# A change to a kernel

A Trainium2 kernel in raw Bass. Each change is traced through the code before it is run; then its result is given, and at the end why.

## The inputs

From the reference program:

~~~python
D_MODEL = 1024
BATCH = 1
SEQ = 512
DEPTH = 1
D_CONV = D_MODEL
CONV_A_WIDTH = 3
EXPAND = 2
D_INNER = EXPAND * D_MODEL
HEAD_DIM = 64
N_HEADS = D_INNER // HEAD_DIM
N_GROUPS = 4
D_STATE = 128
SSD_CONV_WIDTH = 4
CHUNK = 128
D_XBC = D_INNER + 2 * N_GROUPS * D_STATE
D_FF = 2816
FFN_CONV_WIDTH = 3
N_IN = 2 * D_MODEL + 3 * D_CONV + D_INNER + D_XBC + N_HEADS
EPS = 1e-5
DT_MIN = 1e-3
DT_MAX = 1e-1
HGRN_KDIM = 128
HGRN_VDIM = 128
HGRN_HEADS = D_MODEL // HGRN_KDIM
HGRN_WIDTH = HGRN_HEADS * HGRN_KDIM
GLA_CHUNK = 64
SG_CHUNK = 128
SG_GROUP_CH = 128
SG_GROUPS = D_MODEL // SG_GROUP_CH
SG_WIDTH = SG_GROUPS * SG_GROUP_CH
IN_SPLITS = (HGRN_WIDTH, HGRN_WIDTH, HGRN_WIDTH, HGRN_WIDTH, HGRN_WIDTH,
             SG_WIDTH, SG_WIDTH, SG_WIDTH, D_MODEL, D_MODEL)
IN_WIDTH = 5 * HGRN_WIDTH + 3 * SG_WIDTH + 2 * D_MODEL
RMS_EPS = 1e-6
LN_EPS = 1e-5
LB_FLOOR = 1e-20
_drawn_inputs = setup_inputs
def setup_inputs(seed=0):
    out = dict(first_inputs(seed))
    for name, value in second_inputs(seed + 1).items():
        if name != "x":
            out[name + "_2"] = value
    return out
def setup_inputs(seed=0):
    import zlib
    import numpy as np
    out = dict(_drawn_inputs(seed))
    spreads = {}
    factors = {'ssd_conv_b': 3.712,
     'd_skip': 7.921,
     'ssd_norm_w': 5.303,
     'norm_ffn_w': 3.828,
     'ffn_conv_b': 5.904,
     'gnorm_w_2': 4.373,
     'ln_w_2': 6.084,
     'ln_b_2': 30.778,
     'b_s_2': 2.825}
    for name, (base, spread) in spreads.items():
        noise = np.random.default_rng([zlib.crc32(name.encode()), seed]).standard_normal(out[name].shape)
        drawn = base * np.exp(spread * noise) if base else spread * noise
        out[name] = __import__('jax').numpy.asarray(drawn.astype(out[name].dtype))
    for name, factor in factors.items():
        out[name] = (out[name] * factor).astype(out[name].dtype)
    return out
~~~

## The kernel

This version passes the check below. Parts that the changes do not touch are left out, as marked.

~~~python
from contextlib import ExitStack
import numpy as np
import concourse.bass as bass
from concourse import mybir
P = 128
T = 512
D = 1024
KT = D // P
D_INNER = 2 * D
HEADS = 32
HEAD_DIM = 64
GROUPS = 4
D_STATE = 128
D_XBC = D_INNER + 2 * GROUPS * D_STATE
D_FF = 2816
FT = D_FF // P
NCH = T // P
# ... lines 18 to 20 left out
LB_FLOOR = 1e-20
RAW_RING = 4
HI_RING = 3
AHEAD = 2
ACCS = 3
LEVELS = (64, 32, 16, 8, 4)
BOTTOM = 4
LOG_SET = "natural_log_exp_and_others"
F32 = mybir.dt.float32
F32R = mybir.dt.float32r
U8 = mybir.dt.uint8
ALU = mybir.AluOpType
ACT = mybir.ActivationFunctionType
GATE_A, GATE_S, B_A, C_A, V_A, Z, XBC = np.cumsum([0, D, D, D, D, D, D_INNER]).tolist()
DT = XBC + D_XBC
Q2, FF2, FB2, I2, GA2, U2, V2, GB2, MA2, MB2 = (D * k for k in range(10))
PARAMS = [
    ("norm_mix_w", KT), ("conv_a_w", 3 * KT), ("ssd_conv_w", 4 * D_XBC // P), ("ssd_conv_b", D_XBC // P),
    ("dt_bias", 1), ("a_log", 1), ("d_skip", D_INNER // P), ("ssd_norm_w", D_INNER // P),
    ("norm_ffn_w", KT), ("ffn_conv_w", 3 * FT), ("ffn_conv_b", FT), ("final_norm_w", KT),
    ("norm_w_2", KT), ("lower_bounds_2", 2 * KT), ("gnorm_w_2", 1), ("ln_w_2", KT), ("ln_b_2", KT),
    ("final_norm_w_2", KT),
]
PCOL = dict(zip([n for n, _ in PARAMS], np.cumsum([0] + [c for _, c in PARAMS]).tolist()))
NPAR = sum(c for _, c in PARAMS)
SSD_ZONE = []
for _g in range(GROUPS):
    SSD_ZONE += [("ssd_b", _g), ("ssd_c", _g)]
# ... lines 49 to 55 stand in the diff
    out = []
    for g in range(GROUPS):
        if g >= 2:
            out += [("stat", g - 2)]
        out += [("b", g), ("cb", g)] + [("x", g, j) for j in range(4)] + [("state", g)]
    return {k: n for n, k in enumerate(out + [("stat", 2), ("stat", 3)])}
THIRD = third_uses()
def first_stream():
    keys = []
    for j in range(KT):
        keys += [("conv_c", j), ("conv_v", j), ("conv_b", j)]
    keys += [("dt", 0)]
    keys += [("gate_a", j) for j in range(KT)]
    keys += [("a_out", j) for j in range(KT)]
    keys += SSD_ZONE + S_OUT
    keys += [("o", j) for j in range(KT)]
    for j in range(FT):
        keys += [("up1", j), ("up3", j)]
    keys += [("down", j, part) for j in range(KT) for part in range(3)]
    return keys
BATCHES = [("vt", 0), ("vt", 1), ("it", 0)]
BATCH = {b: n for n, b in enumerate(BATCHES)}
PER_BATCH = 4
def batch_blocks(*batches):
    return [b + (m,) for b in batches for m in range(PER_BATCH)]
PROLOGUE = batch_blocks(*BATCHES[:2]) + [("f", 0), ("b", 0), ("q", 0)] + batch_blocks(BATCHES[2])
TURNED = 4
FILL = [
# ... lines 84 to 168 left out
def build(nc, x_in, wall, par_in, consts_in, masks_in, ws_in, bs_in, spill, running, decays, out):
    ctx = ExitStack()
    with ctx:
# ... lines 172 to 197 left out
        tok = fixed("tok", [P, 3, NCH, HEADS], F32)
        decay_b = fixed("decay_b", [P, HEADS, NCH], F32)
# ... lines 200 to 204 left out
        F = base[0] + (ring_at - base[0]) % 2048
        K = 1024
# ... lines 207 to 220 left out
        dtw = place("dtw", [HEADS, 8, T], F32, t0 + 22 * K)
        dsmall = place("dsmall", [HEADS, 2, NCH * HEADS], F32, t0 + 38 * K)
# ... lines 223 to 228 left out
        seg = [place(f"seg{k}", [P, T], F32, t0 + at * K) for k, at in enumerate((24, 26, 56, 58))]
        cexp = [place(f"cexp{k}", [P, T], F32, t0 + at * K) for k, at in enumerate((28, 30, 60, 62))]
        zs = place("zs", [P, 4, T], F32, t0 + 32 * K)
        gsum = place("gsum", [P, GROUPS, T], F32, t0 + 40 * K)
        rows_of = [place(f"rows{k}", [P, T], F32, at) for k, at in enumerate((acum_at, acum_at + 2 * K, F + 112 * K, F + 114 * K))]
# ... lines 234 to 309 left out
        n_sq, n_sum, n_stat, n_root, n_prod = (sem(f"norm_{k}") for k in "sq sum stat root prod".split())
# ... lines 311 to 313 left out
        d_ln, d_acum, d_exp, d_done, d_turned, d_tok = (
            sem(f"dt_{k}") for k in "ln acum exp done turned tok".split())
# ... lines 316 to 318 left out
        s_min, s_exp, s_mat, s_y, s_ytaken = (sem(f"ssd_{k}") for k in "min exp mat y ytaken".split())
# ... lines 320 to 328 left out
        m_done, sq_done, v_dev, v_normed, bs_done = (sem(f"ln_{k}") for k in "mean squares deviation normed bias".split())
# ... lines 330 to 383 left out
        def _(sp):
            def load_x(k):
                sp.dma_start(X[:, k:k + 1], x_in.rearrange("(k p) t -> p k t", p=P)[:, k:k + 1]).then_inc(s_x[k], 16)
            def load_half(n, half):
                ks = slice(half * KT // 2, (half + 1) * KT // 2)
# ... lines 389 to 411 left out
            for half, rows in enumerate((4, 2)):
                ts_ = slice(half * T // 2, half * T // 2 + T // 2)
# ... lines 414 to 418 left out
        def _(pe):
# ... lines 420 to 481 left out
            def last_block():
# ... lines 483 to 485 left out
                for half, acc in enumerate((bank(key), side[2])):
                    ts_ = slice(half * HALF, half * HALF + HALF)
# ... lines 488 to 495 left out
            def last_stat(half):
                ts_ = slice(half * HALF, half * HALF + HALF)
# ... lines 498 to 506 left out
            def batch(key, moving, ready=None):
# ... lines 508 to 512 left out
                for c in range(NCH):
                    cs = slice(c * P, (c + 1) * P)
# ... lines 515 to 518 left out
                    for a in range(2):
# ... lines 520 to 522 left out
                        for j, (x, w) in enumerate(((xh, wh), (xl, wh), (xh, wl))):
                            ins = pe.matmul(batch_bank(b, c)[:], x[:, k, cs], w[:, a], start=k == 0 and j == 0,
# ... lines 525 to 555 left out
            for k in range(KT):
                for x in U:
                    ins = pe.matmul(acc[0:2 * HEADS], w_high[:, n % HI_RING, k, 0:2 * HEADS], x[:, k], start=k == 0 and x is u_high,
# ... lines 559 to 563 left out
            for j in range(3):
                for c in range(NCH):
                    k = j * NCH + c
                    ins = pe.transpose(side[0][:, k * HEADS:(k + 1) * HEADS], dtw[:, j, c * P:(c + 1) * P],
                                 cst[0:HEADS, 0, 0:HEADS])
# ... lines 569 to 581 left out
            def products(g):
                pe.wait_ge(c_silu, 6 * g + 2)
                bank3 = third(("cb", g))
                for c in range(NCH):
                    cs = slice(c * P, (c + 1) * P)
                    ins = pe.matmul(bank3[:, cs], Bc[:, cs], Cc[g % 2][:, cs], start=True, stop=True)
# ... lines 588 to 597 left out
            def heads_y(g, j):
                if j < 2:
                    pe.wait_ge(st_taken, 2 * g + 2)
                else:
                    pe.wait_ge(s_ytaken, 4 * g + j - 1)
                pe.wait_ge(s_mat, 16 * g + 4 * j + 4)
                y = side[2 if j % 2 == 0 else 4]
                for c in range(NCH):
                    cs = slice(c * P, (c + 1) * P)
                    last = []
                    for state in (False, True)[:2 if c else 1]:
                        for e in range(2):
                            h = 2 * j + e
                            rows = slice(HEAD_DIM * e, HEAD_DIM * e + HEAD_DIM)
                            hs = slice(h * HEAD_DIM, (h + 1) * HEAD_DIM)
                            if state:
                                ins = pe.matmul(y[rows, cs], xdec[:, c - 1, hs], cexp[h % 4][:, cs], start=False, stop=True)
                            else:
                                ins = pe.matmul(y[rows, cs], xdt[:, c, hs], seg[h % 4][:, cs], start=True, stop=c == 0)
                            last = last[-1:] + [ins]
                for ins in last:
                    ins.then_inc(s_y, 1)
            def group_sum(g):
                if g < GROUPS - 1:
                    pe.wait_ge(q_low, g + 1)
                    pe.matmul(third(("stat", g))[:], ones_r[:], gsum_high[:], start=True, stop=False)
                    pe.matmul(third(("stat", g))[:], ones_r[:], gsum_low[:], start=False, stop=True).then_inc(s3_done, 1)
                else:
# ... lines 626 to 633 stand in the diff
                for j in {6: (0, 1), 7: (2, 3)}.get(i, ()):
                    turn_ssd(("x", g, j), Y[:, 4 * g + j], 6 * g + 2 + j)
                if i == 8:
                    new_states(g)
                if i == 20:
                    group_sum(g)
            for n, key in enumerate(SSD_ZONE):
                wblock(key, U)
                for g in range(GROUPS):
                    after(g, n - TEN * g)
            pair_blocks(("s_out", 0, 0), ("s_out", 1, 0), (y_high, y_low), y_split, 0, stop=False,
                        between=lambda: group_sum(GROUPS - 1))
            for key in S_OUT[2:]:
                half = key[2]
                wblock(key, (y_high, y_low), at=half * KT, start=half == 0, stop=half == 1,
                       ready=(y_split, KT) if key[1] == 0 else None)
            for j in range(KT):
                wblock(("o", j), (m_high, m_low), ready=None if j else (m_split, 0))
            pair_blocks(("up1", 0), ("up3", 0), U, s_split, KT * FFN_ROWS, between=lambda: stat(1))
            for j in range(1, FT):
                wblock(("up1", j), U)
                wblock(("up3", j), U)
            for j in range(KT):
                for part in range(3):
                    k0 = 0 if part < 2 else 3 * KT - FT
                    at = part * KT if part < 2 else FT - KT
                    wblock(("down", j, part), (f_high, f_low), k0=k0, first=k0, at=at, start=part == 0, stop=part == 2,
# ... lines 661 to 676 left out
            def level(h, n):
# ... lines 678 to 681 left out
                for c in range(NCH):
                    for e in range(2):
                        keys = slice(c * P + half * e, c * P + half * e + half)
                        other = e if n != 1 else 1 - e
                        to = slice(c * P + half * other, c * P + half * other + half)
                        at_half = 1 - other if n in CROSSED else other
                        where = slice(c * P + half * at_half, c * P + half * at_half + half)
# ... lines 689 to 700 left out
            def mix(j):
# ... lines 702 to 708 left out
                for n in range(NCH):
                    cs = slice(n * P, (n + 1) * P)
                    ins = pe.matmul(mix_bank(j)[:, cs], VG[:, j, cs], ws_t[:, j], start=True, stop=True)
                ins.then_inc(t_done if ("mix", j) in TURN else f4_done, 1)
            def output(h):
# ... lines 714 to 717 left out
                for c in range(NCH):
                    cs = slice(c * P, (c + 1) * P)
                    o = side[3][:, cs]
                    pe.matmul(o, values(h, c), att[:, cs], start=True, stop=False)
# ... lines 722 to 734 left out
            def step(h, q):
                for n in LEVELS_AT.get(q, ()):
# ... lines 737 to 778 left out
        def _(act):
# ... lines 780 to 791 left out
            def power(out, src, stat, scale, bias):
                act.wait_ge(n_stat, stat)
                link(act.activation(out[:], src, ACT.Ln, scale=scale, bias=bias))
                act.activation(out[:], out[:], ACT.Exp, scale=-0.5).then_inc(n_root, 1)
# ... lines 796 to 798 left out
            def high_row(k, weight, out):
                act.activation(out[:, k], X[:, k], ACT.Identity, scale=weight).then_inc(n_high, 1)
            def square(n, j, x, second=None):
# ... lines 802 to 805 left out
                if second is not None:
                    ins = act.activation(sq_b[:, j % 2], x, ACT.Square, scale=second)
# ... lines 808 to 814 left out
            def high_half(n, half):
                ks = slice(half * KT // 2, (half + 1) * KT // 2)
# ... lines 817 to 853 left out
                    ahead((name, j))
                    act.wait_ge(a_used, j - 1)
                    evac((name, j), stage[:, j % 2, c])
            ahead(("dt", 0))
            act.wait_ge(s_par, 16)
            wait_block(act, ("dt", 0))
            act.activation(dtw[:, 3], bank(("dt", 0))[0:HEADS], ACT.Identity,
                           bias=par[0:HEADS, PCOL["dt_bias"]:PCOL["dt_bias"] + 1]).then_inc(d_high, 1)
            wait_taken(act, ("dt", 0))
            link(act.activation(dtw[:, 4], dtw[:, 3], ACT.Abs))
            link(act.activation(dtw[:, 4], dtw[:, 4], ACT.Exp, scale=-1.0))
            act.activation(dtw[:, 4], dtw[:, 4], ACT.Ln, bias=1.0).then_inc(d_ln, 1)
            act.activation(dsmall[:, 0, 0:1], par[0:HEADS, PCOL["a_log"]:PCOL["a_log"] + 1], ACT.Exp).then_inc(d_ln, 1)
            act.wait_ge(d_acum, 1)
            act.activation(dtw[:, 2], dtw[:, 2], ACT.Exp).then_inc(d_exp, 1)
            act.activation(dsmall[:, 0, 4:8], dtw[:, 1, P - 1::P], ACT.Exp).then_inc(d_exp, 1)
            for j in range(KT):
                ahead(("gate_a", j))
                evac(("gate_a", j), M[:, j], ACT.Sigmoid)
            def bounds():
                act.wait_ge(lb_v, 1)
                act.activation(lbc[:, 1], lbc[:, 1], ACT.Exp).then_inc(lb_a, 1)
                act.wait_ge(lb_v, 2)
                act.activation(lbc[:, 1], lbc[:, 1], ACT.Ln).then_inc(lb_a, 1)
                act.activation(lbc[:, 2], lbc[:, 2], ACT.Ln).then_inc(lb_a, 1)
            act.preload_act_table_set(LOG_SET)
            for j in range(KT):
# ... lines 881 to 886 stand in the diff
                    act.preload_act_table_set(LOG_SET)
                    table[0] = LOG_SET
            def conv_place(g, e):
                return (Bc[:], Cc[g % 2][:])[e] if e < 2 else Y[:, 4 * g + e - 2]
            def conv_key(g, e):
                return (("ssd_b", g), ("ssd_c", g))[e] if e < 2 else ("ssd_x", 4 * g + e - 2)
            def first_tap(g, e):
                xt = g + (2 * KT if e == 0 else 2 * KT + GROUPS) if e < 2 else 4 * g + (e - 2)
                wait_block(act, conv_key(g, e))
                if e == 0 and g:
                    act.wait_ge(s3_done, THIRD[("cb", g - 1)] + 1)
                if e == 1 and g > 1:
                    act.wait_ge(s_mat, 16 * (g - 1))
                act.activation(conv_place(g, e), bank(conv_key(g, e))[:], ACT.Identity,
                               scale=pcol("ssd_conv_w", xt + 3 * (D_XBC // P)),
                               bias=pcol("ssd_conv_b", xt)).then_inc(c_tap, 1)
            def conv_silu(g, e):
                wait_taken(act, conv_key(g, e))
                act.activation(conv_place(g, e), conv_place(g, e), ACT.Silu).then_inc(c_silu, 1)
                table[0] = "silu"
            def head_exp(g, h):
                n = 8 * g + h
                roots_table()
# ... lines 910 to 917 stand in the diff
            def group_root(g):
                roots_table()
                wait_third(act, ("stat", g))
                act.activation(gsum[:, g], third_bank(("stat", g))[:], ACT.Ln, scale=1.0 / (D_INNER // GROUPS),
                               bias=eps[:, 0:1]).then_inc(s3_free, 1)
                act.wait_ge(s3_free, THIRD[("stat", g)] + 1)
                act.activation(gsum[:, g], gsum[:, g], ACT.Exp, scale=-0.5).then_inc(g_root, 1)
            def gate_z(g, j):
                if g:
                    if j:
                        act.wait_ge(g_sum, 3 * (g - 1) + j)
                    else:
                        act.wait_ge(y_gated, 4 * (g - 1) + 1)
                wait_block(act, ("ssd_z", 4 * g + j))
                ins = act.activation(zs[:, j], bank(("ssd_z", 4 * g + j))[:], ACT.Silu)
                give(ins, ("ssd_z", 4 * g + j))
                table[0] = "silu"
            def beside(g, i):
                if i == 5:
                    wait_third(act, ("b", g))
# ... lines 938 to 951 stand in the diff
                if i == 21:
                    group_root(g)
                if i in (8, 10):
                    gate_z(g, i - 8)
                    gate_z(g, i - 7)
            for n, key in enumerate(SSD_ZONE):
                ahead(key)
                own, e = n // TEN, n % TEN - 1
                if own < GROUPS and 0 <= e < 6:
                    first_tap(own, e)
                for g in range(GROUPS):
                    beside(g, n - TEN * g)
                if key[0] == "gate_s":
                    for j in {2: (0, 1), 4: (2, 3), 6: (4, 5), 7: (6,)}.get(key[1], ()):
                        if j == 0:
                            act.wait_ge(st_done, 2 * GROUPS)
                        if j == 4:
                            act.wait_ge(y_gated, 4 * GROUPS - 3)
# ... lines 970 to 976 stand in the diff
                    conv_silu(own, e - 1)
                    conv_silu(own, e)
            def cast_y(k):
                act.wait_ge(y_normed, k + 1)
                if k == 0:
                    act.wait_ge(s3_done, THIRD[("cb", GROUPS - 1)] + 1)
                    act.wait_ge(s_y, HEADS - 8)
                if k == 3:
                    act.wait_ge(s_y, HEADS)
                act.activation(y_high[:, k], Y[:, k], ACT.Copy).then_inc(y_cast, 1)
            for k in range(3):
                cast_y(k)
            group_square(GROUPS - 1, 3)
            for m, key in enumerate(S_OUT):
                if m == 1:
                    for k in range(8, 12):
                        cast_y(k)
                    group_root(GROUPS - 1)
                    for k in range(12, 16):
                        cast_y(k)
                ahead(key)
# ... lines 998 to 1004 stand in the diff
                ahead(("o", j))
                if j == 0:
                    act.preload_act_table_set(LOG_SET)
                else:
                    act.wait_ge(x_added, j)
                    high_row(j - 1, pcol("norm_ffn_w", j - 1), u_high)
                    square(1, j - 1, X[:, j - 1])
            act.wait_ge(x_added, KT)
            high_row(KT - 1, pcol("norm_ffn_w", KT - 1), u_high)
            square(1, KT - 1, X[:, KT - 1])
            for j in range(FT):
                ahead(("up1", j))
                if j == 0:
                    power(rs, side[0][:], 2, 1.0 / D, eps[:, 0:1])
                ahead(("up3", j))
                act.wait_ge(f_conv, j + 1)
                act.activation(h1_conv[:], h1_conv[:], ACT.Silu).then_inc(f_silu, 1)
            for j in range(KT):
                for part in range(3):
                    ahead(("down", j, part))
                if j == 0:
                    act.preload_act_table_set(LOG_SET)
                else:
                    act.wait_ge(x_added, KT + j)
                    high_row(j - 1, w_both[:, j - 1:j], u_high)
                    square(2, j - 1, X[:, j - 1], pcol("final_norm_w", j - 1))
            act.wait_ge(x_added, 2 * KT)
# ... lines 1032 to 1036 left out
            link(act.activation(rs[:], side[0][:], ACT.Ln, scale=1.0 / D, bias=eps[:, 0:1]))
            act.activation(rs_b[:], rs[:], ACT.Exp, scale=-1.0).then_inc(n_root, 1)
            link(act.activation(rs[:], rs[:], ACT.Exp, scale=-0.5))
            act.wait_ge(n_prod, 1)
            link(act.activation(rs_b[:], rs_b[:], ACT.Ln, scale=1.0 / D, bias=eps[:, 1:2]))
            act.activation(rs_b[:], rs_b[:], ACT.Exp, scale=-0.5).then_inc(n_root, 1)
            def columns_of(tile, b, c):
                return tile[:, 4 * b[1]:4 * b[1] + 4, c * P:(c + 1) * P]
            def evac_batch(b):
                for c in range(NCH):
# ... lines 1047 to 1051 left out
                    if b[0] == "vt":
                        ins = act.activation(columns_of(VG, b, c), src, ACT.Gelu_apprx_tanh, scale=r_tok[:, c:c + 1],
# ... lines 1054 to 1057 left out
            def v_square(c):
                act.wait_ge(m_done, 1)
                link(act.activation(squares.rearrange("p (k d) -> p k d", d=P), VG[:, :, c * P:(c + 1) * P], ACT.Square,
                                    bias=v_mean[:, c:c + 1], accum_out=v_squares[:, c:c + 1]))
            for key in PROLOGUE[2:8]:
                ahead(key)
                for k in {("vt", 0, 2): (0, 1), ("vt", 1, 0): (2, 3), ("vt", 1, 1): (4, 5), ("vt", 1, 2): (6, 7)}.get(key, ()):
# ... lines 1065 to 1072 left out
            def gate_abs(h):
# ... lines 1074 to 1077 left out
                for d in range(2):
                    link.until(ks[d])
                    ks[d] = link.mark(act.activation(g[:, d], g[:, d], ACT.Exp, scale=-1.0))
                return ks
            def gate_soft(h, ks):
                g = AG[:, h % 2, :, 1]
                for d in range(2):
                    link.until(ks[d])
                    act.activation(g[:, d], g[:, d], ACT.Ln, bias=1.0).then_inc(g_soft, 1)
            back = ext[1][:, 1:T + 1]
            def gate_floor(h):
                g = AG[:, h % 2, :, 1]
                ks = []
                for d, e in enumerate((ext[0], back)):
                    act.wait_ge(g_log, 2 * h + d + 1)
                    ks.append(link.mark(act.activation(e, g[:, d], ACT.Abs, bias=lbcol(4, d, h))))
                for d, e in enumerate((ext[0], back)):
                    link.until(ks[d])
                    ks[d] = link.mark(act.activation(e, e, ACT.Exp, scale=-1.0))
                return ks
            def gate_low(h, ks):
                for d, e in enumerate((ext[0], back)):
                    link.until(ks[d])
                    act.activation(e, e, ACT.Ln, scale=lbcol(5, d, h), bias=lbcol(5, d, h)).then_inc(g_low, 1)
# ... lines 1102 to 1107 left out
            def level_exp(h, n):
# ... lines 1109 to 1113 left out
                act.activation(x[:, 0], x[:, 0], ACT.Exp, scale=1.0 if n == 0 else -1.0)
                act.activation(x[:, 1], x[:, 1], ACT.Exp, scale=-1.0 if n == 0 else 1.0).then_inc(x_exp, 1)
            for c, key in enumerate(PROLOGUE[8:], 8):
# ... lines 1117 to 1123 left out
                if key == ("b", 0):
                    v_square(2)
                    v_square(3)
                    link(act.activation(v_scale, v_squares, ACT.Ln, scale=1.0 / D, bias=eps[:, 2:3]))
                    act.activation(v_scale, v_scale, ACT.Exp, scale=-0.5).then_inc(v_dev, 1)
# ... lines 1129 to 1141 left out
            def rstd_of(h):
                act.wait_ge(f4_done, FOURTH[("stat", h)] + 1)
                act.activation(mixed[:], side[4][:], ACT.Ln, scale=1.0 / (P * P), bias=eps[:, 1:2]).then_inc(f4_free, 1)
                act.wait_ge(f4_free, FOURTH[("stat", h)] + 1)
                act.activation(mixed[:], mixed[:], ACT.Exp, scale=-0.5, bias=eps[:, 3:4]).then_inc(o_rstd, 1)
# ... lines 1147 to 1177 left out
            def at_step(h, q, state):
                g, a, tot = AG[:, h % 2, :, 1], AG[:, h % 2, :, 0], tots[:, h % 2]
                gate = h + 1 < KT
                for n in DIFFS_AT.get(q, ()):
# ... lines 1182 to 1184 left out
                if q == 1:
                    act.activation(dtot[:], tot, ACT.Exp).then_inc(e_tot, 1)
# ... lines 1187 to 1189 left out
                if q == 3:
                    for c in range(NCH - 1):
                        cs = slice(c * P, (c + 1) * P)
                        ins = act.activation(edge_k[:, cs], a[:, 0, cs], ACT.Exp, scale=-1.0, bias=tot[:, 0, c:c + 1])
                    ins.then_inc(e_key, 1)
                if q == 6:
                    key_copy(h, 0)
                    act.activation(edge_k[:, P:], a[:, 1, P:], ACT.Exp).then_inc(e_key, 1)
# ... lines 1198 to 1205 left out
                if q == 11:
                    key_copy(h, 1)
                    act.activation(edge_q[:, 0].rearrange("p c t -> p (c t)"), g[:, 0, P:], ACT.Exp).then_inc(e_exp, 1)
                if q == 12:
                    for c in range(NCH - 1):
                        cs = slice(c * P, (c + 1) * P)
                        ins = act.activation(edge_q[:, 1, c], g[:, 1, cs], ACT.Exp, scale=-1.0, bias=tot[:, 1, c:c + 1])
# ... lines 1213 to 1219 left out
                if q == 19:
                    act.wait_ge(o_mm, h + 1)
                    wait_for(act, mx_split, sum(len(m) for m in MIXES[:h + 1]))
# ... lines 1223 to 1227 left out
            def late(h, key):
                if key[0] == "ga":
                    return h < KT - 1
                return key == head_blocks(h)[7] and key in sum(VISIT[h], [])
# ... lines 1232 to 1258 left out
            for half in range(2):
                ts_ = slice(half * T // 2, half * T // 2 + T // 2)
# ... lines 1261 to 1264 left out
                link(act.activation(rs[:, ts_], side[half][:, 0:T // 2], ACT.Ln, scale=1.0 / D, bias=eps[:, 1:2]))
                act.activation(rs[:, ts_], rs[:, ts_], ACT.Exp, scale=-0.5).then_inc(n_root, 1)
        @block.vector
        def _(dve):
            link = Chain(dve, vstep)
            tt, stt, ts, cp = dve.tensor_tensor, dve.scalar_tensor_tensor, dve.tensor_scalar, dve.tensor_copy
            def low(n):
# ... lines 1272 to 1274 left out
                if n == AT[("dt", 0)]:
                    second = slice(HEADS, 2 * HEADS)
# ... lines 1277 to 1286 left out
            def causal(out, x, taps, bias=None):
                if bias is None:
                    link(ts(out, x, taps[-1], None, ALU.mult))
                else:
                    link(ts(out, x, taps[-1], bias, ALU.mult, ALU.add))
# ... lines 1292 to 1318 left out
            def low_half(n, half):
                ks = slice(half * KT // 2, (half + 1) * KT // 2)
# ... lines 1321 to 1389 left out
            give(tt(dtw[:, 3], dtw[:, 3], bank(("dt", 0))[HEADS:2 * HEADS], ALU.add), ("dt", 0))
# ... lines 1391 to 1398 left out
            tt(dec.rearrange("h (c t) -> h c t", t=P), a4[:, :, P - 1:P].to_broadcast([HEADS, NCH, P]), a4,
# ... lines 1400 to 1405 left out
            cp(tok[:].rearrange("p a c h -> p (a c h)"), side[0][:, 0:3 * NCH * HEADS]).then_inc(d_tok, 1)
# ... lines 1407 to 1428 left out
            dve.wait_ge(d_tok, 1)
            dve.wait_ge(s_rows, 16)
            dve.wait_ge(s_decay, 32)
            def conv(g, e):
                key = (("ssd_b", g), ("ssd_c", g))[e] if e < 2 else ("ssd_x", 4 * g + e - 2)
                xt = g + (2 * KT if e == 0 else 2 * KT + GROUPS) if e < 2 else 4 * g + (e - 2)
# ... lines 1435 to 1442 left out
            def take_x(g, j):
# ... lines 1444 to 1448 left out
                for which, dst, n in ((2, xdec, NCH - 1), (0, xdt, NCH)):
                    ins = tt(dst[:, 0:n, j * P:(j + 1) * P].rearrange("p c (h d) -> p c h d", d=HEAD_DIM), src[:, 0:n],
                             tok[:, which, 0:n, h0:h0 + 2].rearrange("p c (h o) -> p c h o", o=1).to_broadcast([P, n, 2, HEAD_DIM]),
                             ALU.mult)
                    ins.then_inc(s_scaled if which == 2 else s3_free, 1)
            def states(g):
                heads = slice(8 * g, 8 * g + 8)
# ... lines 1456 to 1463 left out
            def differences(g, h):
                n = 8 * g + h
                dve.wait_ge(s_row[n % 4], 16 * (n // 4) + 16)
                wait_for(dve, s_y, n - 3)
                for c in range(NCH):
                    cs = slice(c * P, (c + 1) * P)
                    ins = ts(seg[h % 4][:, cs], rows_of[n % 4][:, cs], tok[:, 1, c, n:n + 1], 0.0, ALU.subtract, ALU.min)
                ins.then_inc(s_min, 1)
            def into_c(g, h):
                dve.wait_ge(s_exp, 2 * (8 * g + h) + 1)
                tt(cexp[h % 4][:], cexp[h % 4][:], Cc[g % 2][:], ALU.mult).then_inc(s_mat, 1)
            def into_cb(g, h):
                dve.wait_ge(s_exp, 2 * (8 * g + h) + 2)
                tt(seg[h % 4][:], seg[h % 4][:], CBm[g % 2][:].rearrange("p c t -> p (c t)"), ALU.mult).then_inc(s_mat, 1)
            def take_y(g, j):
                dve.wait_ge(s_y, 8 * g + 2 * j + 2)
                y = Y[:, 4 * g + j]
                stt(y, y, pcol("d_skip", 4 * g + j), side[2 if j % 2 == 0 else 4][:], ALU.mult, ALU.add).then_inc(s_ytaken, 1)
                dve.wait_ge(s_ytaken, 4 * g + j + 1)
                wait_taken(dve, ("ssd_z", 4 * g + j))
                tt(y, y, zs[:, j], ALU.mult).then_inc(y_gated, 1)
            def add_square(g, j):
                dve.wait_ge(g_sq, 4 * g + j + 1)
                if j > 1:
                    dve.wait_ge(g_sum, 3 * g + j - 1)
                tt(gsum[:, g], gsum[:, g], zs[:, j], ALU.add).then_inc(g_sum, 1)
            def norm_row(k):
                dve.wait_ge(g_root, k // 4 + 1)
                dve.wait_ge(y_gated, k + 1)
# ... lines 1493 to 1502 stand in the diff
                    if 1 <= i <= 6:
                        conv(g, i - 1)
                    if i == 5:
                        wait_third(dve, ("cb", g))
                        tt(CBm[g % 2][:], third_bank(("cb", g))[:].rearrange("p (c t) -> p c t", c=NCH),
                           cst[:, 2:3].to_broadcast([P, NCH, P]), ALU.mult).then_inc(s3_free, 1)
                        dve.wait_ge(s3_free, THIRD[("cb", g)] + 1)
# ... lines 1510 to 1523 stand in the diff
                    rows = {25: (0,), 27: (1,), 28: (2,), 30: (3,)} if g < 2 else {22: (0,), 23: (1,), 25: (2,), 26: (3,)}
                    for k in rows.get(i, ()):
                        norm_row(4 * g + k)
            for n, key in enumerate(SSD_ZONE):
                for turn in range(4):
                    if turn == 1:
                        ahead(key)
                    for g in range(GROUPS):
                        beside(g, n - TEN * g, turn)
            def split_y(k):
                dve.wait_ge(y_cast, k + 1)
                tt(y_low[:, k], Y[:, k], y_high[:, k].bitcast(F32), ALU.subtract).then_inc(y_split, 1)
            last = GROUPS - 1
            wait_block(dve, ("gate_s", KT - 1))
            for k in range(3):
                split_y(k)
            add_square(last, 3)
            for m, key in enumerate(S_OUT):
                if m == 1:
                    for k in range(8, 12):
                        split_y(k)
                    norm_row(12)
                    for k in range(12, 16):
                        if k < 15:
                            norm_row(k + 1)
                        split_y(k)
                    dve.wait_ge(y_split, 2 * KT)
                ahead(key)
                if m == 0:
                    for k in range(3, 8):
                        split_y(k)
                if key[2] == 0 or key[1] == 0:
                    continue
                for j in (0, 1) if key[1] == 1 else (key[1],):
                    done = ("s_out", j, 1)
                    wait_block(dve, done)
                    give(tt(sums[:], sig_s[j][:], bank(done)[:], ALU.mult), done)
                    wait_taken(dve, done)
                    link(tt(M[:, j], M[:, j], sums[:], ALU.add))
                    split(M[:, j], m_high[:, j], m_low[:, j], m_split)
                    dve.wait_ge(m_split, j + 1)
            def residual(n, j, key, x, both=False, rows=None, weight=None):
                if j and rows is not None:
                    low_row(rows, j - 1, weight(j - 1), *U)
                if j >= 2:
                    add_squares(n, j - 1, both)
                wait_block(dve, key)
# ... lines 1571 to 1629 left out
            for key in PROLOGUE[2:11]:
                ahead(key)
                for k in {("vt", 0, 2): (0, 1), ("vt", 1, 0): (2, 3), ("vt", 1, 1): (4, 5), ("vt", 1, 2): (6, 7)}.get(key, ()):
# ... lines 1633 to 1707 left out
            def put(h, n):
# ... lines 1709 to 1716 left out
                elif n in CROSSED:
                    half = P // 2
                    mask = masks[:, n - 1].rearrange("p (c t) -> p c t", c=NCH)
                    for e in range(2):
                        rows, here_, there = slice(half * e, half * e + half), slice(half * e, half * e + half), slice(half * (1 - e), half * (1 - e) + half)
# ... lines 1722 to 1772 left out
            def at_step(h, q):
# ... lines 1774 to 1776 left out
                for n in PAIRS_AT.get(q, ()):
                    pair(h, n)
                for n in DIFFS_AT.get(q, ()):
                    diff(h, n)
                for n in PUTS_AT.get(q, ()):
# ... lines 1782 to 1849 left out
            for j in range(KT):
                ahead(("out", j))
                if j == 0:
                    dve.wait_ge(s_back, 16 * KT // 2)
                if j < KT - 1:
                    residual(3, j, ("out", j), X2)
            add_squares(3, KT - 2)
            def last_row(half, acc):
                ts_ = slice(half * T // 2, half * T // 2 + T // 2)
                dve.wait_ge(half_done, half + 1)
                tt(X2[:, KT - 1, ts_], X2[:, KT - 1, ts_], acc[:, 0:T // 2], ALU.add).then_inc(x_added, 1)
            last_row(0, bank(("out", KT - 1)))
            for half in range(2):
                ts_ = slice(half * T // 2, half * T // 2 + T // 2)
                dve.wait_ge(n_root, 5 + half)
                for k in range(KT):
                    stt(X2[:, k, ts_], X2[:, k, ts_], pcol("final_norm_w_2", k), rs[:, ts_], ALU.mult, ALU.mult).then_inc(s_fin, 1)
                    if half == 0 and k == 0:
                        last_row(1, side[2])
        @block.gpsimd
        def _(pool):
            pool.wait_ge(d_acum, 1)
            pool.dma_start(running, dtw[:, 1]).then_inc(s_rows, 16)
            pool.wait_ge(d_exp, 2)
            pool.dma_start(decays, dsmall[:, 0, 4:8]).then_inc(s_decay, 16)
            pool.wait_ge(s_rows, 16)
            pool.wait_ge(s_decay, 16)
            pool.dma_start(decay_b[:].rearrange("p h c -> p (h c)"),
# ... lines 1878 to 1885 stand in the diff
            pool.dma_start(ws_t[:], ws_in).then_inc(s_ws, 16)
            scratch = spill.rearrange("(k p) t -> p k t", p=P)
            for k in range(0, KT, 2):
                pool.wait_ge(x_scaled, k + 2)
                pool.dma_start(scratch[:, k:k + 2], X[:, k:k + 2]).then_inc(s_spill, 16)
            pool.dma_start(bs_row[:], bass.AP(bs_in.tensor, bs_in.offset, [[0, P], [P, KT], [1, P]])).then_inc(s_bs, 16)
            pool.wait_ge(s_split, KT * SECOND + KT)
            for k, key in zip(range(0, KT, 2), PROLOGUE[2 * PER_BATCH - 1:]):
                wait_block(pool, key)
                pool.dma_start(u_high[:, k:k + 2], n_high_rows[:, k:k + 2]).then_inc(s_moved, 16)
                pool.dma_start(u_low[:, k:k + 2], n_low_rows[:, k:k + 2]).then_inc(s_moved, 16)
            pool.wait_ge(s_spill, 16 * KT // 2)
            pool.wait_ge(o_sq, KT)
            for k in range(0, KT, 2):
                pool.dma_start(X2[:, k:k + 2], scratch[:, k:k + 2]).then_inc(s_back, 16)
def cols(v, n):
    return np.asarray(v).reshape(-1, P).T
def consts():
    i = np.arange(P)
    near = i[:, None] // BOTTOM == i[None, :] // BOTTOM
    back, on = near & (i[:, None] >= i[None, :]), near & (i[:, None] <= i[None, :])
    return np.stack([np.eye(P), np.ones((P, P)), i[:, None] <= i[None, :], back, on], 1).astype(np.float32)
def level_masks():
    t = np.arange(T) % P
    s = np.arange(P)[:, None]
    q = t[None, :]
    out = [(s // (2 * h) == q // (2 * h)) & (s // h != q // h) for h in LEVELS]
    return np.stack(out, 1).astype(np.float32)
def weight_block(w, key):
# ... lines 1915 to 1918 left out
    first = dict(conv_c=C_A, conv_v=V_A, conv_b=B_A, gate_a=GATE_A, gate_s=GATE_S, ssd_b=XBC + D_INNER,
                 ssd_c=XBC + D_INNER + GROUPS * D_STATE, ssd_x=XBC, ssd_z=Z)
# ... lines 1921 to 1931 left out
    if name == "dt":
        columns = 2 * list(range(DT, DT + HEADS)) + list(range(DT - P + 2 * HEADS, DT))
# ... lines 1934 to 1942 left out
def kernel(**inputs):
# ... lines 1944 to 1949 left out
    for name, n in PARAMS:
        v = w[name]
        if name in pad:
            pad[name][:HEADS, 0] = v[0]
# ... lines 1954 to 1973 left out
    running = nc.dram_tensor("running", (HEADS, T), F32, kind="Internal").ap()
    decays = nc.dram_tensor("decays", (HEADS, NCH), F32, kind="Internal").ap()
# ... lines 1976 to 1978 left out
~~~

## The check

Each version is built for the chip and then run in the instruction-level simulator with its race detector on. The run must end, and the outputs must be finite and agree with the reference within bounds. A version can fail by a data race, a semaphore race, a deadlock, NaN or inf, wrong values, a read of memory that it has not written, or a refusal by the build. The simulator fills memory that was never written with NaN and refuses most reads of bytes that still belong to an earlier tile.

## Change 1, to the kernel above

~~~diff
--- before.py
+++ after.py
@@ -49,7 +49,13 @@
     SSD_ZONE += [("ssd_x", 4 * _g + _j) for _j in range(4)] + [("ssd_z", 4 * _g + _j) for _j in range(4)]
 SSD_ZONE += [("gate_s", _j) for _j in range(KT)]
 TEN = 10
-TAKE = {11: 0, 13: 1, 15: 2, 17: 3}
+TAKE = {13: (0, 1), 17: (2, 3)}
+MIN_AT = {7: (0, 1), 9: (2, 3), 13: (4, 5), 14: (6, 7)}
+EXP_AT = {9: (0, 1), 11: (2, 3), 14: (4, 5), 15: (6, 7)}
+INTO_AT = {10: (0, 1), 12: (2, 3), 15: (4, 5), 16: (6, 7)}
+BY_SCALAR = (3, 7)
+def mins_until(n):
+    return sum(k % 8 not in BY_SCALAR for k in range(n + 1))
 S_OUT = [("s_out", 0, 0), ("s_out", 1, 0), ("s_out", 0, 1), ("s_out", 1, 1)]
 S_OUT += [("s_out", _j, _half) for _j in range(2, KT) for _half in range(2)]
 def third_uses():
@@ -626,8 +632,9 @@
                     pe.wait_ge(g_sum, 3 * g + 3)
                     pe.matmul(third(("stat", g))[:], ones, gsum[:, g], start=True, stop=True).then_inc(s3_done, 1)
             def after(g, i):
-                if i in (10, 12, 14, 16):
-                    heads_y(g, (i - 10) // 2)
+                if i in (12, 16):
+                    heads_y(g, (i - 12) // 2)
+                    heads_y(g, (i - 12) // 2 + 1)
                 if i == 4:
                     turn_ssd(("b", g), Bc, 6 * g)
                     products(g)
@@ -881,6 +888,7 @@
                 ahead(("a_out", j))
                 if j == 2:
                     bounds()
+            act.wait_ge(d_tok, 1)
             table = [LOG_SET]
             def roots_table():
                 if table[0] != LOG_SET:
@@ -910,8 +918,14 @@
                 act.wait_ge(s_row[n % 4], 16 * (n // 4) + 16)
                 wait_for(act, s_y, n - 3)
                 act.activation(cexp[h % 4][:], rows_of[n % 4][:], ACT.Exp).then_inc(s_exp, 1)
-                act.wait_ge(s_min, n + 1)
-                act.activation(seg[h % 4][:], seg[h % 4][:], ACT.Exp).then_inc(s_exp, 1)
+                if h in BY_SCALAR:
+                    for c in range(NCH):
+                        cs = slice(c * P, (c + 1) * P)
+                        ins = act.activation(seg[h % 4][:, cs], rows_of[n % 4][:, cs], ACT.Relu, scale=-1.0, bias=tok[:, 1, c, n:n + 1])
+                    link(ins)
+                else:
+                    act.wait_ge(s_min, mins_until(n))
+                act.activation(seg[h % 4][:], seg[h % 4][:], ACT.Exp, scale=-1.0 if h in BY_SCALAR else 1.0).then_inc(s_exp, 1)
             def group_square(g, j):
                 act.wait_ge(y_gated, 4 * g + j + 1)
                 act.activation(zs[:, j] if j else gsum[:, g], Y[:, 4 * g + j], ACT.Square).then_inc(g_sq, 1)
@@ -938,14 +952,13 @@
                     if g:
                         act.wait_ge(st_done, 2 * g)
                     act.activation(Btok[:].rearrange("p c t -> p (c t)"), third_bank(("b", g))[:], ACT.Copy).then_inc(s3_free, 1)
-                if i - 1 in TAKE:
-                    group_square(g, TAKE[i - 1])
+                for j in TAKE.get(i - 1, ()):
+                    group_square(g, j)
                 if i == 9:
                     wait_third(act, ("state", g))
                     act.activation(xdec[:, 0], third_bank(("state", g))[:], ACT.Copy).then_inc(s3_free, 1)
-                if i in (9, 11, 13, 15):
-                    head_exp(g, i - 9)
-                    head_exp(g, i - 8)
+                for h in EXP_AT.get(i, ()):
+                    head_exp(g, h)
                 if i == 19 and g < GROUPS - 1:
                     act.wait_ge(g_sum, 3 * g + 3)
                     act.activation(gsum_high[:], gsum[:, g], ACT.Copy).then_inc(q_high, 1)
@@ -970,7 +983,7 @@
                         if j == 5:
                             act.wait_ge(g_sum, 3 * GROUPS - 2)
                         if j == 6:
-                            act.wait_ge(s_min, HEADS - 3)
+                            act.wait_ge(s_min, mins_until(HEADS - 4))
                         evac(("gate_s", j), sig_s[j][:], ACT.Sigmoid)
                         table[0] = "sigmoid"
                 if own < GROUPS and e in (1, 3, 5):
@@ -998,7 +1011,7 @@
                 if m == 0:
                     for k in range(3, 8):
                         cast_y(k)
-                    act.wait_ge(s_min, HEADS - 2)
+                    act.wait_ge(s_min, mins_until(HEADS - 3))
                     evac(("gate_s", KT - 1), sig_s[KT - 1][:], ACT.Sigmoid)
                     table[0] = "sigmoid"
             for j in range(KT):
@@ -1493,10 +1506,9 @@
                 stt(Y[:, k], Y[:, k], pcol("ssd_norm_w", k), gsum[:, k // 4], ALU.mult, ALU.mult).then_inc(y_normed, 1)
             def beside(g, i, turn):
                 if turn == 0:
-                    if i in (10, 12, 14, 16):
-                        for h in (i - 10, i - 9):
-                            into_c(g, h)
-                            into_cb(g, h)
+                    for h in INTO_AT.get(i, ()):
+                        into_c(g, h)
+                        into_cb(g, h)
                     for j in {7: (0, 1), 8: (2, 3)}.get(i, ()):
                         take_x(g, j)
                 if turn == 1:
@@ -1510,14 +1522,15 @@
                     if i == 9:
                         states(g)
                 if turn == 2:
-                    if i in (7, 9, 11, 13):
-                        differences(g, i - 7)
-                        differences(g, i - 6)
+                    for h in MIN_AT.get(i, ()):
+                        if h not in BY_SCALAR:
+                            differences(g, h)
                 if turn == 3:
-                    if i in TAKE:
-                        take_y(g, TAKE[i])
-                    if i - 1 in TAKE and TAKE[i - 1]:
-                        add_square(g, TAKE[i - 1])
+                    for j in TAKE.get(i, ()):
+                        take_y(g, j)
+                    for j in TAKE.get(i - 1, ()):
+                        if j:
+                            add_square(g, j)
                     if i == 19 and g < GROUPS - 1:
                         dve.wait_ge(q_high, g + 1)
                         tt(gsum_low[:], gsum[:, g], gsum_high[:].bitcast(F32), ALU.subtract).then_inc(q_low, 1)
@@ -1878,8 +1891,8 @@
                            bass.AP(decays.tensor, decays.offset, [[0, P], [1, NCH * HEADS]])).then_inc(s_decay, 16)
             for n in range(HEADS):
                 if n >= 4:
-                    pool.wait_ge(s_exp, 2 * (n - 4) + 1)
-                    pool.wait_ge(s_min, n - 4 + 1)
+                    pool.wait_ge(s_exp, 2 * (n - 4) + (2 if (n - 4) % 8 in BY_SCALAR else 1))
+                    pool.wait_ge(s_min, mins_until(n - 4))
                 row = running[n:n + 1, :]
                 pool.dma_start(rows_of[n % 4][:], bass.AP(row.tensor, row.offset, [[0, P], [1, T]])).then_inc(s_row[n % 4], 16)
             wait_block(pool, ("vt", 0, 0))
~~~

### Trace

1. The hunks in order.
 - Constants: `TAKE` goes from {11: 0, 13: 1, 15: 2, 17: 3} to `{13: (0, 1), 17: (2, 3)}`; `MIN_AT`, `EXP_AT`, `INTO_AT`, `BY_SCALAR = (3, 7)` and `mins_until` are new.
 - PE `after`: heads_y moves to i = 12 and 16, two per visit (side[2], side[4], s_y).
 - ACT: a wait on d_tok.
 - ACT `head_exp`: heads 3 and 7 write seg[3] by Relu from rows_of and tok.
 - ACT `beside`: group_square over tuples (g_sq), head_exp by EXP_AT.
 - ACT gate_s 6 and 7: s_min thresholds.
 - DVE `beside`: into_c/into_cb by INTO_AT, differences by MIN_AT without heads 3 and 7, take_y and add_square over tuples (g_sum).
 - Pool: row ring waits on s_exp and s_min.

2. Relu arithmetic. The old path gives min(row - tok, 0), then Exp. The new path gives `ACT.Relu, scale=-1.0, bias=tok[:, 1, c, n:n+1]`, which is max(tok - row, 0), the negative of the old value; then Exp with scale -1.0. The results agree. The Trainium skill's ScalarE page defines ACTIVATE as func(scale*in + bias) with a per-partition bias, and lists relu in every table set, so LOG_SET loaded by `roots_table()` serves.

3. Is tok written before ACT reads it? `cp(tok[:]...).then_inc(d_tok, 1)` is the writer, and `act.wait_ge(d_tok, 1)` stands before the zone. Closed. Does Exp read seg[3] before the Relus land? `link(ins)` marks the last of the four, and ACT is strict FIFO by the same skill's queue description. The body of the chain class is left out, but `link` is used for exactly such dependent pairs in `power`.

4. s_min counts. DVE increments once per non-scalar head, in the order 0, 1, 2, 4, 5, 6 in each group. For n = 2, `mins_until` is 3; for n = 4 it is 4; for n = 31 it is 24. Gate_s 6 needs head 28: `mins_until(28)` = 18 + 4 = 22, met by the fourth difference of group 3. Gate_s 7 needs 23. Each threshold means the intended head.

5. Row ring. For n = 7 the slot's last user is head 3: s_exp >= 2*3 + 2 = 8, the second increment of head 3, which follows its Relus on ACT. For n = 8 it is head 4: s_exp >= 9 covers the cexp read and `mins_until(4)` = 4 covers the DVE read. The slot is free in both cases.

6. seg reuse: `wait_for(act, s_y, n - 3)` stands in head_exp before the Relu. Head 7 needs s_y 8g+4, so head 3 has been consumed by PE. The first write to seg[3] moves from DVE to ACT; earlier users of those bytes lie in left-out lines, and nothing is assumed about them.

7. Does the new timetable cycle inside a group? For g = 0: INTO at i = 10 gives s_mat 4 and at i = 12 gives s_mat 8, so PE at i = 12 runs heads_y 0 and 1, and s_y reaches 4. DVE at i = 13, turn 2, does differences 4 and 5 (s_y 1 and 2), then turn 3 takes y 0 and 1. ACT at i = 14 does group_square 0 and 1 (y_gated 1 and 2), then head_exp 4 and 5. DVE differences 6 (s_y 3) fall at i = 14; ACT does 6 and 7 at i = 15; INTO at 15 and 16 gives s_mat 16. PE at i = 16 runs heads_y 2 and 3 with s_ytaken 1 and 2 already given. DVE takes 2 and 3 at i = 17. No cycle there. The PSUM banks side[2] and side[4] are each released by s_ytaken before heads_y 2 and 3 write them.

8. The squares. ACT runs `for j in TAKE.get(i - 1, ())`, so j = 0, 1 at i = 14 and j = 2, 3 at i = 18. DVE add_square follows: j = 1 at i = 14, j = 2 and 3 at i = 18. For g = 0, i = 18 is n = 18 and exists; gate_z(1, 2) at n = 20 waits g_sum 2, given at 18. Good for the first groups.

9. Does i = 18 exist for the last group? SSD_ZONE holds, per group, b, c, four x and four z, ten keys; four groups give 40, and `("gate_s", _j) for _j in range(KT)` adds 8. So n runs 0 to 47, and for g = 3, i = n - 30 ends at 17. Index 18 is never reached for g = 3.

10. What runs in its place? In the old table j = 2 was taken at i = 15 and squared and added at i = 16 (n = 46), so only j = 3 was left over. After the zone ACT has `group_square(GROUPS - 1, 3)` and DVE has `add_square(last, 3)`; both name only j = 3. The printed tails of both queues, up to and through the S_OUT loop, contain no group_square(3, 2) and no add_square(3, 2). With the new table j = 2 of group 3 is therefore neither squared nor added.

11. Counts. g_sq: groups 0 to 2 give 12; group 3 gives j = 0 and 1 at n = 44, then j = 3 after the zone: 15 in all. DVE reaches `add_square(last, 3)`, whose first line is `dve.wait_ge(g_sq, 4 * g + j + 1)` = 16. No other group_square call remains, so 15 is the maximum. Its second wait, g_sum >= 3*3 + 3 - 1 = 11, is also out of reach: groups 0 to 2 give 9 and add_square(3, 1) gives 10.

12. Who else stops? PE `group_sum(3)` waits `g_sum, 3 * g + 3` = 12 between the first s_out blocks, and ACT `group_root(3)` waits for its result. DVE cannot go on to `ahead` or the later splits. Does anything before this already stop? Gate_s 4 needs y_gated 13 (take 0 at n = 43) and gate_s 5 needs g_sum 10 (n = 44), both reached. So the zone completes and the stall follows it.

13. Weighing. The Relu path, the ring and the s_min counts hold in the printed lines. The missing j = 2 of the last group leaves DVE one short on g_sq on every schedule; no value reaches an output. The forecast is a run that never ends: DVE waiting for g_sq 16 with 15 given.

Verdict before the run: it deadlocks (chance of passing: 3 in 100).

### Result

The version deadlocked.

~~~text
DeadlockException: Deadlock detected!
simulate(): machine quiescent with 40 timeline(s) still parked — deadlock:
  core 0 I-10550: parked on SemWait { wait: SyncWait { sync_type: semaphore, id: 153, ant_name: Some("ssd_third"), wait_mode: sem_ge_imm, wait_value: Some(32), wait_reg: None }, receive_overhead_ns: 4 }
  core 0 I-13391: parked on SemWait { wait: SyncWait { sync_type: semaphore, id: 172, ant_name: Some("g_sq"), wait_mode: sem_ge_imm, wait_value: Some(16), wait_reg: None }, receive_overhead_ns: 11 }
  core 0 I-15878: parked on SemWait { wait: SyncWait { sync_type: semaphore, id: 106, ant_name: Some("block_done"), wait_mode: sem_ge_imm, wait_value: Some(182), wait_reg: None }, receive_overhead_ns: 8 }
  core 0 I-3582: parked on SemWait { wait: SyncWait { sync_type: semaphore, id: 179, ant_name: Some("y_split"), wait_mode: sem_ge_imm, wait_value: Some(4), wait_reg: None }, receive_overhead_ns: 29 }
~~~

## Trying a fix

Steps 9 to 11 found this: DVE is parked on `g_sq` 16, with 15 given. The park on `y_split` 4 shows PE stopped after DVE's three splits. The repair supplies group 3's missing j = 2 square and addition after the zone, keeping the paired timetable.

~~~diff
--- before.py
+++ after.py
@@ -998,4 +998,5 @@
                     act.wait_ge(s_y, HEADS)
                 act.activation(y_high[:, k], Y[:, k], ACT.Copy).then_inc(y_cast, 1)
+            group_square(GROUPS - 1, 2)
             for k in range(3):
                 cast_y(k)
@@ -1549,4 +1550,5 @@
             last = GROUPS - 1
             wait_block(dve, ("gate_s", KT - 1))
+            add_square(last, 2)
             for k in range(3):
                 split_y(k)
~~~

`take_y(3, 2)` at n = 47 supplies `y_gated` 15, so the new square brings `g_sq` to 15 and the new addition `g_sum` to 11. The existing j = 3 calls then reach 16 and 12, which releases `group_sum(3)`. Both additions precede the casts and splits, so they close no cycle. The remaining risk is a left-out reuse of `zs[:, 2]`, or a left-out wait on the old `s_min` total of 32 where only 24 is now given. Chance of passing: 85 in 100.

The patched version passed the check.

The run confirms that the added pair lets the program end with values in bounds; the patched version was not run on a chip. This cures the fault, since j = 2 enters the sum. That `y_split` 4 is PE's wait rests on the left-out body of `pair_blocks`. The early place adds waits in front of later work: the first casts now follow `y_gated` 15 and the first splits `g_sq` 15. By the counts, a place beside the j = 3 calls would also do.

## Why change 1 failed

The deciding rule is the code's own count: a wait for at least a count ends only if the remaining instructions can raise the semaphore that far. Before the change, the square and the addition of j = 2 fell at i = 16, inside the last group's 17, so the code after the zone had only j = 3 to finish. A chip would hang on the same wait (not run).

The trace in hindsight. The forecast was right, and steps 9 to 11 decided it.

Step 12 is false in "PE `group_sum(3)` waits `g_sum, 3 * g + 3` = 12": the message shows a wait on y_split, likely PE's in the `pair_blocks` call, so PE likely parks before it reaches that g_sum wait. Its clause on ACT waiting for the group's result fits the ssd_third wait for 32, as the stat of group 3 is entry 31 of `THIRD`.

Steps 3 and 6 lean on left-out lines, the chain class behind `link` and earlier users of the seg[3] bytes. The patched version keeps the Relu path and passed, which settles both for the simulator.

To carry over. When a change moves work to later loop visits or batches it, find the last index that the final group reaches, and check that the code after the loop finishes every item whose visit falls beyond it, in each engine's queue.
